# A change to a kernel

A Trainium2 kernel in raw Bass. Each change is traced through the code before it is run; then its result is given, and at the end why.

## The inputs

From the reference program:

~~~python
D_MODEL = 1024
BATCH = 1
SEQ = 512
DEPTH = 1
D_CONV = 1024
CONV_WIDTH = 31
RWKV_HEAD = 64
RWKV_HEADS = D_MODEL // RWKV_HEAD
D_RWKV = RWKV_HEADS * RWKV_HEAD
DECAY_LORA = 64
AAA_LORA = 64
TS_WIDTH = 3 * D_RWKV + DECAY_LORA + AAA_LORA
SPLITS = (D_CONV, 2 * D_CONV, 3 * D_CONV, 3 * D_CONV + TS_WIDTH, 3 * D_CONV + TS_WIDTH + D_RWKV, 3 * D_CONV + TS_WIDTH + D_RWKV + D_MODEL)
D_IN = 3 * D_CONV + TS_WIDTH + D_RWKV + 2 * D_MODEL
RWKV_SPLITS = (D_RWKV, 2 * D_RWKV, 3 * D_RWKV, 3 * D_RWKV + DECAY_LORA)
RMS_EPS = 1e-6
LN_EPS = 1e-5
GN_EPS = 64e-5
L2_EPS = 1e-12
DEPTH_2 = 2
CHUNK = 64
N_META = 16
Q_BLOCK = 128
N_A = max(1, DEPTH_2 // 2)
N_B = DEPTH_2 - N_A
N_HEADS = 8
A_HEAD_DIM = D_MODEL // N_HEADS
A_KV_HEADS = 2
IDX_HEADS = 8
IDX_DIM = 64
TOPK_MAX = 256
A_Q = N_HEADS * A_HEAD_DIM
A_KV = A_KV_HEADS * A_HEAD_DIM
A_IDXQ = IDX_HEADS * IDX_DIM
A_IN = A_Q + 2 * A_KV + A_IDXQ + IDX_DIM + IDX_HEADS
B_HEAD_DIM = D_MODEL // (2 * N_HEADS)
def setup_inputs(seed=0):
    out = dict(first_inputs(seed))
    for name, value in second_inputs(seed + 1).items():
        if name != "x":
            out[name + "_2"] = value
    return out
def setup_inputs(seed=0):
    import zlib
    import numpy as np
    out = dict(_drawn_inputs(seed))
    spreads = {}
    factors = {'ada_b': 3.27,
     'conv_b': 7.898,
     'conv_ln_b': 8.0,
     'rwkv_w2': 7.831,
     'rwkv_a0': 3.773,
     'rwkv_gn_b': 7.48,
     'qn_a_2': 5.697,
     'kn_a_2': 5.196,
     'lam_q1_2': 4.857,
     'lam_k1_2': 4.694,
     'lam_q2_2': 6.633,
     'conv_b_2': 4.414,
     'kn_b_2': 3.287,
     'qn_b_2': 3.739,
     'subln_b_2': 2.695}
    for name, (base, spread) in spreads.items():
        noise = np.random.default_rng([zlib.crc32(name.encode()), seed]).standard_normal(out[name].shape)
        drawn = base * np.exp(spread * noise) if base else spread * noise
        out[name] = __import__('jax').numpy.asarray(drawn.astype(out[name].dtype))
    for name, factor in factors.items():
        out[name] = (out[name] * factor).astype(out[name].dtype)
    return out
~~~

## The kernel

This version passes the check below. Parts that the changes do not touch are left out, as marked.

~~~python
from contextlib import ExitStack
from itertools import chain
import math
import numpy as np
import concourse.bass as bass
from concourse import mybir
F32 = mybir.dt.float32
F32R = mybir.dt.float32r
ALU = mybir.AluOpType
ACT = mybir.ActivationFunctionType
P = 128
S = 512
# ... lines 13 to 40 left out
    at = 0
# ... lines 42 to 53 left out
CI, CONE, CBLK, CPAIR, CLEV = 0, 128, 256, 384, 512
# ... lines 55 to 116 left out
SIGNALS = {
    "sums": "x_sum mod_sum table mean_sum var_sum stats_sum meta_sum res_a_sum ffn0_sum res_b_sum",
    "unit": "unit",
    "pair_sums": "lora_w lora_a kk_sum square turned bonus MV_sum To_turned To_crossed W_sum X_sum XT_sum PQ_sum "
                 "Rp_sum KV_sum O_sum oc_sum gn_sum",
    "a_sums": "wi_turned index ka_sum va_turned qa_sum",
    "a_maps": "a_scores a_turned a_applied",
    "b_sums": "lam_sum kb_sum vb_turned qb_sum ob_sum",
    "b_maps": "b_scores b_turned b_applied",
# ... lines 126 to 132 stand in the diff
    "act_a_maps": "a_exp a_weights a_PT_act a_o oa_hi",
    "act_rows": "res_a_hi res_a_sq res_a_log res_a_rstd ffn0_hi ffn0_sq ffn0_log ffn0_rstd "
                "res_b_hi res_b_sq res_b_log res_b_rstd n2_hi",
    "act_ffn": "tap0 f_silu f_hi",
    "act_b": "lam_exp kb_sq kb_log kb_rs Vb qb_sq qb_log qb_rs",
    "act_b_maps": "b_exp b_scaled b_PT_act b_o ob_sq ob_log ob_rs ob_hi",
# ... lines 139 to 145 stand in the diff
    "dve_a_maps": "a_max a_neg a_inv a_PT oa",
    "dve_rows": "res_a1 res_a res_a_n res_a_squares ffn0 ffn0_n ffn0_squares res_b1 res_b res_b_n res_b_squares ffn1 n2",
    "dve_ffn": "U_zero U tap1 taps f_gated f0 f1",
# ... lines 149 to 161 left out
    def up(self, step, *key):
        name = SIGNAL_OF[step]
        n = self.n[name] = self.n.get(name, 0) + 1
        assert not self.known or self.value[(step, *key)] == n, (step, key)
        assert self.known or (step, *key) not in self.value, (step, key)
        self.value[(step, *key)] = n
        return self.sems[name], 1
    def at(self, step, *key):
        assert not self.known or (step, *key) in self.value, (step, key)
        return self.sems[SIGNAL_OF[step]], self.value.get((step, *key), 1)
# ... lines 172 to 174 left out
    def wait_ge(self, sem, value):
        if self.seen.get(id(sem), 0) < value:
            self.seen[id(sem)] = value
            self.engine.wait_ge(sem, value)
# ... lines 179 to 181 left out
def build(nc, wall, xT, vecs, consts, onehot, relt, lora, metaT, outT, gdram, odram):
    ctx = ExitStack()
    with ctx:
        tally = Tally(lambda name: ctx.enter_context(nc.semaphore("s_" + name)))
# ... lines 186 to 194 stand in the diff
        s_raw = [ctx.enter_context(nc.semaphore(f"s_raw{i}")) for i in range(NRAW)]
        s_ada = [ctx.enter_context(nc.semaphore(f"s_ada{i}")) for i in range(16)]
        s_c, s_con, s_x, s_xb, s_tab, s_gd, s_lora, s_od, s_res, s_meta, s_tz, s_out = (
            ctx.enter_context(nc.semaphore(n)) for n in
            ("s_c", "s_con", "s_x", "s_xb", "s_tab", "s_gd", "s_lora", "s_od", "s_res", "s_meta", "s_tz", "s_out"))
        s_ol = [ctx.enter_context(nc.semaphore(n)) for n in ("s_ol0", "s_ol1")]
        cur = [0]
        def keep(name, cols, dt=F32, parts=P):
            t = sb(name, cur[0], cols, dt, parts)
            cur[0] += (cols * 4 + 31) // 32 * 32
            return t
        raw = [keep(f"raw{i}", SLOT) for i in range(NRAW)]
        whi = [keep(f"whi{i}", SLOT, F32R) for i in range(NSPL)]
        wlo = [keep(f"wlo{i}", SLOT, F32R) for i in range(NSPL)]
        vec = keep("vec", NV)
        con = keep("con", NC)
# ... lines 211 to 216 stand in the diff
        def col_of(name, j, n):
            return vec[:, VEC[name] + j:VEC[name] + j + n]
# ... lines 219 to 221 left out
        ident, ones, blk = cst(CI), cst(CONE), cst(CBLK)
        omu, ka1, kk256 = own[:, 0:25], own[:, 25:33], own[:, 33:41]
        hhi = grid(sb("hhi", top, 8 * S, F32R), 8)
        hlo = grid(sb("hlo", top + 16384, 8 * S, F32R), 8)
        u = grid(sb("u", top + 32768, 8 * 542), 8)
        uv = u[:, :, 30:542]
        z1 = top + 32768 + 8 * 542 * 4
        xt = grid(sb("xt", z1, 8 * S), 8)
# ... lines 230 to 245 left out
        def tmp(name, cols, parts=P):
            t = sb(name, m[0], cols, F32, parts)
            m[0] += cols * 4
            return t
# ... lines 250 to 257 left out
        vx1 = tmp("vx1", S)
        exi, exo, tB = grid(tmp("exi", 520), 8), tmp("exo", S), tmp("tB", S)
        AR = [tmp(f"AR{i}", 2 * S).rearrange("p (t a n) -> p t a n", t=4, a=2) for i in range(2)]
        Kf, Bf = tmp("Kf", S), tmp("Bf", S)
        Tt, Mt = (tmp(n, 1024).rearrange("p (g a n) -> p g a n", g=8, a=2) for n in ("Tt", "Mt"))
        Ktk, Btk, Vtk = (grid(tmp(n, S), 4) for n in ("Ktk", "Btk", "Vtk"))
        AM, PQ = parts(tmp("AM", 1024)), parts(tmp("PQ", 1024))
        To = [parts(tmp(f"To{i}", S)) for i in range(2)]
        X, XT, Wb = (parts(tmp(n, S)) for n in ("X", "XT", "Wb"))
# ... lines 267 to 272 stand in the diff
        lor, lw = tmp("lor", 1024), tmp("lw", S)
# ... lines 274 to 279 stand in the diff
        rowsof = [slice(0, 64), slice(64, 128)]
        def by4(ap):
# ... lines 282 to 284 left out
        def by_parity(ap):
            return ap.rearrange("p (t r n) -> p r t n", t=4, r=2)
        def two_banks(bb, lo):
            return PS[:, bb[0]:bb[1] + 1, lo:lo + 256].rearrange("p r (t n) -> p r t n", t=4)
        yhi = grid(sb("yhi", z1 + 4096, 8 * S, F32R), 8)
        ylo = grid(sb("ylo", z1 + 20480, 8 * S, F32R), 8)
        keep8 = grid(sb("keep8", z1 + 36864, 8 * S), 8)
        mm = grid(sb("mm", z1 + 53248, 8 * S), 8)
# ... lines 293 to 308 left out
        def blockmem(name, cols, dt=F32, parts=P):
# ... lines 310 to 378 left out
        for what, _, _, nk in units:
# ... lines 380 to 387 left out
        banks = {}
# ... lines 389 to 425 left out
        def tensor(e):
# ... lines 427 to 465 left out
            def x_sum():
                on.wait_ge(s_con, 16)
                on.wait_ge(*at("x_squares", 7))
                e.matmul(PS[:, 1, :], ones, acc0[:, :], start=True, stop=True).then_inc(*up("x_sum"))
# ... lines 470 to 494 left out
            def take(b, key, then):
# ... lines 496 to 498 left out
                banks[key] = b
# ... lines 500 to 505 left out
            def fill(j):
                for kind, p, n in fills(j):
                    b = made[0] % 2
                    made[0] += 1
                    on.wait_ge(*at(*left[b]))
# ... lines 511 to 516 stand in the diff
                b2 = bank(("a", j), ("aa", j))
                on.wait_ge(*at("lw"))
                e.matmul(PS[:, b, :], lor[0:64, j * P:(j + 1) * P], lw[0:64, :], start=True, stop=True).then_inc(*up("lora_w", j))
# ... lines 520 to 527 stand in the diff
                yield
            def core(j):
                ar = AR[j % 2]
                def turn(name, src, *then):
                    b = bank((name, j), *then)
                    for t in range(4):
                        q = e.transpose(PS[:, b, t * P:(t + 1) * P], src(t), ident)
# ... lines 535 to 577 left out
                turn("V", lambda t: vx[j % 2][:, t * P:(t + 1) * P], ("Vtk", j))
                on.wait_ge(*at("K", j))
                turn("K", lambda t: Kf[:, t * P:(t + 1) * P], ("Ktk", j))
                yield
                square(Kf, "Mt")
                yield
                b = bank(("XT", j), ("X", j, 0))
                on.wait_ge(*at("To_first", j))
                beside(b, lambda rows, g: To[0][rows, g, :], lambda rows, g: eye2[rows, :]).then_inc(*up("To_turned", j))
                bb = pair_of(("To", j), ("XT", j, 0))
                crossing(bb, lambda rows, g: eye2[rows, :], lambda rows, g: To[0][rows, g, :]).then_inc(*up("To_crossed", j))
                yield
# ... lines 590 to 597 stand in the diff
                    on.wait_ge(*at("To", j, lev))
                    on.wait_ge(*at("X", j, lev - 1))
                    crossing(bb, lambda rows, g: To[lev % 2][rows, g, :], lambda rows, g: X[rows, g, :]).then_inc(*up("W_sum", j, lev))
                    yield
                    if lev == 1:
                        bb = pair_of(("MV", j), ("MV", j))
                        on.wait_ge(*at("Mt", j, 1))
                        on.wait_ge(*at("Vtk", j))
                        crossing(bb, lambda rows, g: Mt[rows, g, 0, :],
                                 lambda rows, g: Vtk[rows, g % 4 ^ (rows.start // 64), 64 * (g // 4):64 * (g // 4) + 64]
                                 ).then_inc(*up("MV_sum", j))
# ... lines 609 to 615 stand in the diff
                        across((6, 7), 256, heads(Ktk), heads(Vtk), False)
                        yield
                    if lev < 5:
                        bb = pair_of(("X", j, lev), ("X", j, lev))
                    b2 = bank(("XT", j, lev), ("XT", j, lev))
                    on.wait_ge(*at("XT", j, lev - 1))
                    on.wait_ge(*at("W", j, lev))
                    if lev < 5:
                        crossing(bb, lambda rows, g: XT[rows, g, :], lambda rows, g: Wb[rows, g, :]).then_inc(*up("X_sum", j, lev))
                    beside(b2, lambda rows, g: Wb[rows, g, :], lambda rows, g: XT[rows, g, :]).then_inc(*up("XT_sum", j, lev))
                    yield
                bb = pair_of(("PQ", j), ("PQ", j), ("PQ_end", j))
                on.wait_ge(*at("MV", j))
                on.wait_ge(*at("XT", j, 5))
                crossing(bb, lambda rows, g: XT[rows, g, :], lambda rows, g: AM[rows, g, :], P).then_inc(*up("PQ_sum", j))
                yield
                bb = pair_of(("Rp", j), ("Ph", j))
                on.wait_ge(*at("PQ", j))
                on.wait_ge(*at("PQ_end", j))
                across(bb, 0, part(PQ, 0), steps_r(Tt))
                across(bb, 256, part(PQ, 0), heads(Btk), False).then_inc(*up("Rp_sum", j))
                yield
                across((6, 7), 0, part(PQ, 1), steps_r(Tt), False)
                across((6, 7), 256, heads(Btk), part(PQ, 1), False).then_inc(*up("KV_sum", j))
                yield
            def side(j):
                on.wait_ge(*at("Rp", j))
                on.wait_ge(*at("Ph", j))
                for c in range(1, 8):
                    o = 64 * (c // 2)
                    on.wait_ge(*at("S", j, c - 1))
                    if c < 7:
                        for rows in rowsof:
                            e.matmul(PS[rows, 6 + c % 2, 256 + o:320 + o], Ph[rows, c, :], Sc[rows, (c - 1) % 2, :],
                                     start=False, stop=True, skip_group_check=True)
                    for rows in rowsof:
                        q = e.matmul(PS[rows, 6 + c % 2, o:o + 64], Sc[rows, (c - 1) % 2, :], Rp[rows, c * 64:c * 64 + 64],
                                     start=False, stop=True, skip_group_check=True)
                    q.then_inc(*up("O_sum", j, c))
# ... lines 655 to 666 stand in the diff
            run(BEFORE, c=nothing(), s=nothing(), p=prep(0), f=fill(-1), t=nothing())
            for j in range(8):
                run(PERIOD, c=core(j), s=side(j - 1) if j else nothing(), p=prep(j + 1) if j < 7 else nothing(), f=fill(j),
# ... lines 670 to 673 left out
            for j in range(8):
# ... lines 675 to 681 left out
                if j == 5:
                    on.wait_ge(*at("oc", 7))
                    on.wait_ge(*at("conv_sum"))
                    e.matmul(PS[:, 6, :], ones, acc2[:, :], start=True, stop=True).then_inc(*up("mean_sum"))
            for j in range(8):
# ... lines 687 to 690 left out
                if j == 2:
                    on.wait_ge(*at("conv_sq", 7))
                    e.matmul(PS[:, 7, :], ones, acc1[:, :], start=True, stop=True).then_inc(*up("var_sum"))
# ... lines 694 to 922 left out
            def attend():
# ... lines 924 to 931 left out
                def scores(n, maps):
# ... lines 933 to 940 left out
                    for lo in range(0, w, m_):
                        hi_ = min(lo + m_, w)
# ... lines 943 to 1002 left out
        def scalar(e):
# ... lines 1004 to 1010 left out
            def act(out, src, func, **kw):
                if func in (ACT.Ln, ACT.Exp):
                    log_exp()
                elif func in (ACT.Sigmoid, ACT.Silu, ACT.Tanh):
                    table[0] = func
                return e.activation(out, src, func, **kw)
# ... lines 1017 to 1031 left out
            def power(dst, n, b, scale, eps, log, rsqrt):
                log_exp()
                dst = dst[:, T - n:T] if n > S else dst[:, 0:n]
                act(sv(dst, n), psv(n, b), ACT.Ln, scale=scale, bias=epscol[eps]).then_inc(*up(*log))
                on.wait_ge(*at(*log))
                act(dst, dst, ACT.Exp, scale=-0.5).then_inc(*up(*rsqrt))
            on.wait_ge(s_c, 16)
            act(sc, vec[:, VEC["c"]:VEC["c"] + 8], ACT.Silu).then_inc(*up("sc"))
            for k in range(8):
# ... lines 1041 to 1043 left out
                act(sq0[:, k % 2, :], xt[:, k, :], ACT.Square).then_inc(*up("x_sq", k))
# ... lines 1045 to 1047 left out
            for k in range(8):
                if k % 4 == 0:
                    on.wait_ge(*at("gs", k // 4))
                act(hhi[:, k, :], xt[:, k, :], ACT.Identity, bias=mod[:, k:k + 1],
                    scale=gs[:, k:k + 1]).then_inc(*up("h_hi", k))
# ... lines 1053 to 1064 left out
            def fill(j):
                for kind, p, n in fills(j):
# ... lines 1067 to 1071 left out
                    if kind in ("low", "mix"):
# ... lines 1073 to 1075 left out
                        if q == 2:
                            on.wait_ge(*at("low", 0, 0))
                            act(lw[0:64, :], lw[0:64, :], ACT.Tanh).then_inc(*up("lw"))
                        if q > 1:
                            on.wait_ge(*at(*shifts[q - 2]))
                        act(zs[q % 2][:, 1:S + 1], src, ACT.Identity,
                            scale=col("rwkv_mu", mu)).then_inc(*up("shifted", kind, p, n))
                    elif kind == "rog":
                        if p:
                            on.wait_ge(*at("os", p - 1))
                        act(og_[:, :], src, ACT.Silu).then_inc(*up("rog", p))
# ... lines 1087 to 1089 left out
                    else:
                        room = min(p, 3)
                        if room < 3:
                            on.wait_ge(*at("bonus", 6))
                            on.wait_ge(*at("bv", 6))
                            on.wait_ge(*at("K", 6))
                        else:
                            on.wait_ge(*at("rk", 7))
                            on.wait_ge(*at("K", 7))
                        act(sg8[:, p, :], src, ACT.Sigmoid).then_inc(*up("gate_sg", p))
                    yield
            def prep(j):
                dd = dds[j % 3]
                if j:
                    on.wait_ge(*at("K", j - 1))
# ... lines 1105 to 1110 stand in the diff
                on.wait_ge(*at("lora_a", j))
                act(aa[:, :], PS[:, banks["a", j], :], ACT.Sigmoid, bias=col("rwkv_a0", j)).then_inc(*up("aa", j))
                yield
# ... lines 1114 to 1119 stand in the diff
                on.wait_ge(*at("kk_log", j))
                act(tB[:, :], tB[:, :], ACT.Exp, scale=-0.5).then_inc(*up("kk_rs", j))
                yield
                on.wait_ge(*at("cs_mid", j))
                act(exi[:, :, 1:65], by8(cs[:, :]), ACT.Exp, scale=-DECAY)
                act(exi[:, :, 0:1], dd[:, 0:8].unsqueeze(2), ACT.Exp, scale=DECAY).then_inc(*up("exi", j))
                act(exo[:, :], cs[:, :], ACT.Exp, scale=DECAY).then_inc(*up("exo", j))
                act(dd[:, 16:24], dd[:, 16:24], ACT.Exp, scale=DECAY).then_inc(*up("D", j))
                yield
                yield
            def core(j):
# ... lines 1131 to 1136 stand in the diff
                turned("V", Vtk, "Vtk")
                turned("K", Ktk, "Ktk")
                yield
                yield
                yield
                turned("B", Btk, "Btk")
                on.wait_ge(*at("turned", "A", j))
                to, made_a = AM.rearrange("p (h t) n -> p t h n", h=2), PS[:, banks["A", j], :].rearrange("p (t h n) -> p t h n", t=4, h=2)
                for half, rows in enumerate(rowsof):
                    for r in range(2):
                        q = act(to[rows, r:4:2, :, 0:64], made_a[rowsof[r], r ^ half:4:2], ACT.Copy)
                q.then_inc(*up("Atk", j))
                yield
                for lev in range(1, 6):
                    on.wait_ge(*at("W_sum", j, lev))
                    act(by_bank(Wb), crossed_banks([banks["W", j, lev, r] for r in range(2)]), ACT.Copy).then_inc(*up("W", j, lev))
                    yield
                    if lev == 1:
                        on.wait_ge(*at("MV_sum", j))
                        act(by_bank(AM[:, :, 64:128]), crossed_banks([banks["MV", j, r] for r in range(2)]), ACT.Copy).then_inc(*up("MV", j))
# ... lines 1157 to 1161 left out
                act(PQ[:, 0:8:2, :], by4(PS[:, banks["PQ", j, 0], :]), ACT.Copy, scale=-1.0).then_inc(*up("PQ", j))
                act(PQ[:, 1:8:2, :], by4(PS[:, banks["PQ", j, 1], :]), ACT.Copy, scale=-1.0).then_inc(*up("PQ_end", j))
# ... lines 1164 to 1166 left out
                on.wait_ge(*at("D", j))
                state(j, 0)
                yield
            def state(j, c):
                act(Sc[:, c % 2, :], PS[:, 6 + c % 2, 256 + c // 2 * 64:320 + c // 2 * 64], ACT.Copy,
                    scale=dds[j % 3][:, 16 + c:17 + c]).then_inc(*up("S", j, c))
            def side(j):
                for c in range(1, 7):
                    on.wait_ge(*at("O_sum", j, c))
                    state(j, c)
# ... lines 1177 to 1186 stand in the diff
                yield
            for _ in fill(-2):
                pass
            run(BEFORE, c=nothing(), s=nothing(), p=prep(0), f=fill(-1), t=nothing())
            def cut_rows():
                for k in range(8):
                    if k == 0:
                        on.wait_ge(*at("Ph", 7))
                    if k < 7:
                        on.wait_ge(s_ol[k // 4], (64, 48)[k // 4])
                    else:
                        on.wait_ge(*at("os", 7))
                    act(yhi[:, k, :], keep8[:, k, :] if k < 7 else os_[:, :], ACT.Copy).then_inc(*up("y_hi", k))
# ... lines 1200 to 1204 left out
            def squares(*ks):
                for k in ks:
# ... lines 1207 to 1209 left out
                    act(t1b[:, k % 2, :], uv[:, k, :], ACT.Square).then_inc(*up("conv_square", k))
# ... lines 1211 to 1215 left out
            for j in range(8):
# ... lines 1217 to 1231 left out
                for k in {5: (0, 1, 2), 6: (3, 4), 7: (5, 6, 7)}.get(j, ()):
                    on.wait_ge(*at("conv_gated", k))
                    act(yhi[:, k, :], uv[:, k, :], ACT.Copy).then_inc(*up("y2_hi", k))
            h_last = count.next - 1
            for j in range(8):
# ... lines 1237 to 1240 left out
                act(mhi[:, j, :], mm[:, j, :], ACT.Copy).then_inc(*up("m_hi", j))
            for j in range(8):
# ... lines 1243 to 1246 left out
                act(Hx[:, j, :], x2[:, j, :], ACT.Copy, scale=col("final_g", j)).then_inc(*up("H0", j))
# ... lines 1248 to 1250 left out
                act(nhi[:, j, :], H[:, j, :], ACT.Copy, scale=col("ln_attn_g_2", j)).then_inc(*up("n0_hi", j))
# ... lines 1252 to 1254 left out
                act(sq3[:, 1, :], Hx[:, j, :], ACT.Square).then_inc(*up("x3_sq", j))
            act(sqm[:, :, :], H[:, :, 0:16], ACT.Square).then_inc(*up("meta_sq"))
# ... lines 1257 to 1530 left out
        def vector(e):
# ... lines 1532 to 1534 left out
            def gate_step(i):
                g, kp = units[i][1:3]
                on.wait_ge(*landed(i))
                for k in range(2):
# ... lines 1539 to 1542 left out
                    else:
                        on.wait_ge(*(at("gate_half", i) if k else at("ada_dve", i - 1 if units[i - 1][0] == "ada" else ada_unit[g, kp - 1])))
                        e.scalar_tensor_tensor(gates[g - 4], r, sck, gates[g - 4], ALU.mult,
                                               ALU.add).then_inc(*up(("gate_half", "ada_dve")[k], i))
            def ahead(upto):
                for i in count.ahead(upto):
                    if units[i][0] == "ada":
                        gate_step(i)
                    elif LO[i] == "lo_dve":
                        w = slice(0, units[i][3] * P)
                        on.wait_ge(*at("hi", i))
                        e.tensor_tensor(wlo[slot[i]][:, w], room_of(i)[:, w], whi[slot[i]][:, w].bitcast(F32),
                                        ALU.subtract).then_inc(*up("lo_dve", i))
# ... lines 1556 to 1562 left out
            def accumulate(k, src, dst, name, first_free=None):
                if k == 0:
                    e.tensor_copy(dst, src).then_inc(*up(name, k))
                else:
                    on.wait_ge(*at(name, k - 1))
                    e.tensor_tensor(dst, dst, src, ALU.add).then_inc(*up(name, k))
            def part_of(kp):
                i = ada_unit[BY_DVE, kp]
                on.wait_ge(*landed(i))
                for k in range(2):
# ... lines 1573 to 1578 left out
                    else:
                        on.wait_ge(*(at("mod_half", i) if k else at("ada_dve", ada_unit[BY_DVE, kp - 1])))
                        e.scalar_tensor_tensor(macc[:, :], r, sck, macc[:, :], ALU.mult, ALU.add).then_inc(*up(*name))
            def mod_end(g):
                on.wait_ge(*at("mod_sum", g))
                sums = PS[:, group_bank[g], 0:4]
                e.tensor_tensor(mod[:, 4 * g:4 * g + 4], sums, vec[:, VEC["ada_b"] + 4 * g:VEC["ada_b"] + 4 * g + 4],
                                ALU.add).then_inc(*up("mod", g))
            def h_half(r):
# ... lines 1588 to 1590 left out
                e.scalar_tensor_tensor(gs[:, 4 * r:4 * r + 4], mod[:, 8 + 4 * r:12 + 4 * r], 1.0, col_of("norm_g", 4 * r, 4),
                                       ALU.add, ALU.mult).then_inc(*up("gs", r))
                for k in range(4 * r, 4 * r + 4):
                    if k % 4 == 0:
                        on.wait_ge(*at("gs", r))
                    e.tensor_scalar(hg[:, k % 2, :], xt[:, k, :], gs[:, k:k + 1], mod[:, k:k + 1], ALU.mult,
                                    ALU.add).then_inc(*up("hg", k))
                    on.wait_ge(*at("hg", k))
                    on.wait_ge(*at("h_hi", k))
                    e.tensor_tensor(hlo[:, k, :], hg[:, k % 2, :], hhi[:, k, :].bitcast(F32), ALU.subtract).then_inc(*up("h", k))
# ... lines 1601 to 1614 left out
            count.next = count.done = 16
            h_half(0)
# ... lines 1617 to 1622 stand in the diff
            def convolution():
                for j in range(8):
# ... lines 1625 to 1629 left out
                    e.tensor_scalar(ca[0][:, :], u[:, j, 0:512], col("conv_k", j), col("conv_b", j), ALU.mult,
                                    ALU.add).then_inc(*up("tap", j, 0))
                    for w in range(1, 31):
                        out = ca[w % 2][:, :] if w < 30 else u[:, j, 30:542]
                        on.wait_ge(*at("tap", j, w - 1))
                        e.scalar_tensor_tensor(out, u[:, j, w:w + 512], col("conv_k", w * 8 + j), ca[(w - 1) % 2][:, :],
                                               ALU.mult, ALU.add).then_inc(*(up("tap", j, w) if w < 30 else up("conv", j)))
# ... lines 1637 to 1657 left out
            def fill(j):
                for kind, p, n in fills(j):
# ... lines 1660 to 1662 left out
                    if kind in ("low", "mix"):
                        mu = 24 if kind == "low" else 8 * n + p
                        dst = lw if kind == "low" else (rr, kx, vx)[n][p % 2]
                        q = shifts.index((kind, p, n))
                        on.wait_ge(*at("cols"))
                        on.wait_ge(*at("shifted", kind, p, n))
                        if p > 1:
                            on.wait_ge(*at(*(("bonus", p - 2), ("K", p - 2), ("turned", "V", p - 2))[n]))
                        e.scalar_tensor_tensor(dst[:, :], PS[:, k % 2, :], omu[:, mu:mu + 1], zs[q % 2][:, 0:S],
                                               ALU.mult, ALU.add).then_inc(*up(kind, p, n))
# ... lines 1673 to 1678 stand in the diff
                e.tensor_tensor_scan(cs[:, :], con[:, CSCAN:CSCAN + 512], s_w[:, :], 0.0, ALU.mult,
                                     ALU.add).then_inc(*up("cs", j))
# ... lines 1681 to 1684 left out
                on.wait_ge(*at("kk_sum", j))
                e.tensor_scalar(tB[:, :], PS[:, banks["kk", j], :], 65536.0 * 1e-24, None, ALU.max).then_inc(*up("kk_max", j))
                on.wait_ge(*at("dd", j))
                e.tensor_tensor(dd[:, 16:24], dd[:, 0:8], dd[:, 8:16], ALU.subtract).then_inc(*up("dd_gap", j))
                on.wait_ge(*at("dd_gap", j))
                e.tensor_tensor(dd[:, 16:23], dd[:, 16:23], dd[:, 1:8], ALU.subtract)
# ... lines 1691 to 1696 stand in the diff
                yield
                on.wait_ge(*at("kk", j))
                on.wait_ge(*at("exi", j))
                if j > 1:
                    on.wait_ge(*at("Rp", j - 2))
                def by_chunk(ap):
                    return ap.rearrange("p t (r n) -> p t r n", r=2)
                ex = exi.rearrange("p (t r) n -> p t r n", r=2)
                e.tensor_tensor(by_chunk(AR[j % 2][:, :, 0, :]), by_chunk(by4(kk[:, :])), ex[:, :, :, 0:64], ALU.mult).then_inc(*up("A", j))
                on.wait_ge(*at("aa", j))
                if j:
                    on.wait_ge(*at("turned", "B", j - 1))
                e.tensor_tensor(Bf[:, :], kk[:, :], aa[:, :], ALU.mult).then_inc(*up("b_raw", j))
                on.wait_ge(*at("b_raw", j))
                on.wait_ge(*at("exo", j))
                e.tensor_tensor(Bf[:, :], Bf[:, :], exo[:, :], ALU.mult).then_inc(*up("B", j))
# ... lines 1713 to 1715 left out
                e.tensor_tensor(Kf[:, :], k_[:, :], exo[:, :], ALU.mult).then_inc(*up("K", j))
                on.wait_ge(*at("R", j))
                e.scalar_tensor_tensor(r_[:, :], r_[:, :], col("rwkv_r_k", j), k_[:, :], ALU.mult,
                                       ALU.mult).then_inc(*up("rk", j))
                yield
            def core(j):
                pairmask = con[:, CPAIR:CPAIR + P].unsqueeze(1).broadcast_to([P, 4, P])
                def square(dst, out):
                    for g in range(2):
                        on.wait_ge(*at("square", out, j, g))
                        e.tensor_tensor(dst[:, 4 * g:4 * g + 4, :, :].rearrange("p g a n -> p g (a n)"),
                                        by4(PS[:, banks[out, j, g], :]), pairmask, ALU.mult).then_inc(*up(out, j, g))
                def off(lev):
                    mk = con[:, CLEV + 64 * lev:CLEV + 64 * lev + 64].unsqueeze(1).broadcast_to([P, 8, 64])
                    e.tensor_tensor(To[lev % 2][:, :, :], Tt[:, :, 0, :], mk, ALU.mult).then_inc(*up("To", j, lev))
# ... lines 1731 to 1734 left out
                square(Tt, "Tt")
                on.wait_ge(*at("Tt", j, 1))
# ... lines 1737 to 1742 stand in the diff
                yield
                on.wait_ge(*at("To_turned", j))
                e.tensor_tensor(X[:, :, :], eye8, by8(PS[:, banks["XT", j], :]), ALU.subtract).then_inc(*up("X", j, 0))
                on.wait_ge(*at("To_crossed", j))
                e.tensor_tensor(by_bank(XT), eye2.unsqueeze(1).unsqueeze(1).broadcast_to([P, 2, 4, 64]),
                                crossed_banks([banks["To", j, r] for r in range(2)]), ALU.subtract).then_inc(*up("XT", j, 0))
                yield
                on.wait_ge(*at("bonus", j))
                e.tensor_tensor(bv[j % 2][:, :], PS[:, banks["bonus", j], :], vx[j % 2][:, :], ALU.mult).then_inc(*up("bv", j))
                yield
                for lev in range(1, 6):
# ... lines 1754 to 1756 left out
                    if lev < 5:
# ... lines 1758 to 1760 left out
                        e.tensor_tensor(by_bank(X), by_bank(X), crossed_banks([banks["X", j, lev, r] for r in range(2)]),
                                        ALU.subtract).then_inc(*up("X", j, lev))
                    on.wait_ge(*at("XT_sum", j, lev))
                    e.tensor_tensor(XT[:, :, :], XT[:, :, :], by8(PS[:, banks["XT", j, lev], :]),
                                    ALU.subtract).then_inc(*up("XT", j, lev))
# ... lines 1766 to 1768 left out
                bb = [banks["Rp", j, n] for n in range(2)]
                e.tensor_tensor(by_parity(Rp[:, :]), two_banks(bb, 0), AR[j % 2][:, :, 1, :].rearrange("p t (r n) -> p r t n", r=2),
                                ALU.add).then_inc(*up("Rp", j))
                eye = eye2.unsqueeze(1).unsqueeze(1).broadcast_to([P, 2, 4, 64])
                e.tensor_tensor(Ph.rearrange("p (t r) n -> p r t n", r=2), two_banks(bb, 256), eye, ALU.add).then_inc(*up("Ph", j))
# ... lines 1774 to 1786 stand in the diff
                on.wait_ge(*at("gn_g", j))
                e.scalar_tensor_tensor(oc[:, :], oc[:, :], col("rwkv_gn_b", j), bv[j % 2][:, :], ALU.add,
                                       ALU.add).then_inc(*up("gn_b", j))
                on.wait_ge(*at("gn_b", j))
                on.wait_ge(*at("rog", j))
                if j:
                    on.wait_ge(s_od, 16 * j)
                e.tensor_tensor(os_[:, :], oc[:, :], og_[:, :], ALU.mult).then_inc(*up("os", j))
                yield
            for _ in fill(-2):
# ... lines 1797 to 1799 left out
            def cut_rows():
                for k in range(8):
                    on.wait_ge(*at("y_hi", k))
                    e.tensor_tensor(ylo[:, k, :], keep8[:, k, :] if k < 7 else os_[:, :], yhi[:, k, :].bitcast(F32),
                                    ALU.subtract).then_inc(*up("y", k))
# ... lines 1805 to 1809 left out
            def norm_steps():
                on.wait_ge(*at("conv", 7))
                e.tensor_tensor(acc2[:, :], uv[:, 0, :], uv[:, 1, :], ALU.add).then_inc(*up("conv_add", 1))
                for k in range(2, 8):
                    on.wait_ge(*at("conv_add", k - 1))
                    e.tensor_tensor(acc2[:, :], acc2[:, :], uv[:, k, :],
                                    ALU.add).then_inc(*(up("conv_add", k) if k < 7 else up("conv_sum")))
# ... lines 1817 to 1822 left out
                for k in range(8):
                    e.tensor_tensor(uv[:, k, :], uv[:, k, :], mean[:, :], ALU.subtract).then_inc(*up("conv_centred", k))
# ... lines 1825 to 1830 left out
            for j in range(8):
# ... lines 1832 to 1834 left out
                on.wait_ge(*at("gate_sg", j))
# ... lines 1836 to 1841 left out
            for j in range(8):
# ... lines 1843 to 1849 left out
                for k in {5: (0, 1, 2), 6: (3, 4), 7: (5, 6, 7)}.get(j, ()):
# ... lines 1851 to 1854 left out
                    e.tensor_tensor(ylo[:, k, :], uv[:, k, :], yhi[:, k, :].bitcast(F32), ALU.subtract).then_inc(*up("y2", k))
# ... lines 1856 to 2257 left out
        def gpsimd(e):
# ... lines 2259 to 2289 left out
            def made_a():
                while units[count.next][0] in ("a_in", "a_out"):
                    what, _, k0, nk = units[count.next]
# ... lines 2293 to 2429 left out
def lay_out(x):
# ... lines 2431 to 2449 left out
    cols = lambda a: np.asarray(a).reshape(-1, P).T
# ... lines 2451 to 2479 left out
~~~

## The check

Each version is built for the chip and then run in the instruction-level simulator with its race detector on. The run must end, and the outputs must be finite and agree with the reference within bounds. A version can fail by a data race, a semaphore race, a deadlock, NaN or inf, wrong values, a read of memory that it has not written, or a refusal by the build. The simulator fills memory that was never written with NaN and refuses most reads of bytes that still belong to an earlier tile.

## Change 1, to the kernel above

~~~diff
--- before.py
+++ after.py
@@ -126,7 +126,7 @@
     "hi": "hi",
     "act_start": "sc x_sq x_log x_rstd h_hi",
     "act_gate": "sg og gsig",
-    "act_pair": "shifted lw s_w aa kk_sq kk_log kk_rs k_scale exi exo D rog gate_sg Vtk Ktk Btk Atk MV W PQ PQ_end S oc gn_sq gn_log gn_rs",
+    "act_pair": "shifted lw s_w aa kk_sq kk_log kk_rs rk_hi gn_mean k_scale exi exo D rog gate_sg Vtk Ktk Btk Atk MV W PQ PQ_end S oc gn_sq gn_log gn_rs",
     "act_out": "y_hi conv_square conv_log conv_rstd conv_silu y2_hi m_hi",
     "act_norm": "H0 n0_hi x3_sq meta_sq stats_ln stats_log stats_rstd stats_first",
     "act_a": "ki wtok rel ka_sq ka_log ka_rs Vk qa_sq qa_log qa_rs",
@@ -139,7 +139,7 @@
     "lo_dve": "lo_dve gate_half ada_dve",
     "dve_start": "x_squares x_normed mod_half mod_part mod gsb gs hg h u",
     "dve_pair": "A R K To tap conv cols shift_zero low mix cs dd kk_max dd_gap cs_mid kk k_mod b_raw B rk "
-                "Tt Mt To_first bv X XT Rp Ph gn_mean gn_g gn_b os",
+                "Tt Mt To_first bv X XT Rp Ph kk_lo rk_lo oc_lo gn_lo gn_g gn_b os",
     "dve_out": "y mm conv_add conv_sum mean conv_centred conv_sq conv_normed conv_gated y2 gated mixed m x2",
     "dve_norm": "n0 x3_squares stats_0 stats_1 stats_meta",
     "dve_a": "ki_raw wi qi score ka_raw round above equal ranks picked ka va qa_raw qa",
@@ -186,9 +186,13 @@
         up, at = tally.up, tally.at
         base = 16512
         room = 229344
+        at_byte = {}
         def sb(name, off, cols, dt=F32, parts=P):
             assert base + off + cols * 4 <= room, (name, off + cols * 4)
+            at_byte[name] = off
             return nc.alloc_sbuf_tensor_at(name, [parts, cols], dt, offset=base + off)
+        def cut_of(name, cols):
+            return sb(name + "_cut", at_byte[name], cols, F32R)
         def grid(t, k):
             return t.rearrange("p (k n) -> p k n", k=k)
         PS = ctx.enter_context(nc.psum_tensor("PS", [P, 8, 512], F32))
@@ -211,6 +215,7 @@
         mod = keep("mod", 24)
         small = keep("small", 88)
         own = keep("own", 48)
+        onesr, blkr = keep("onesr", P, F32R), keep("blkr", P, F32R)
         top = cur[0]
         def col(name, j=0):
             return vec[:, VEC[name] + j:VEC[name] + j + 1]
@@ -267,6 +272,8 @@
         Rp, oc, og_, sqo, os_ = (tmp(n, S) for n in ("Rp", "oc", "og_", "sqo", "os"))
         bv = [tmp(f"bv{i}", S) for i in range(2)]
         Sc = grid(tmp("Sc", 128), 2)
+        centre = tmp("centre", P)
+        centre = cut_of("centre", P)
         assert m[0] <= z1 + 73728
         m[0] = z1 + 73728
         rr0, kx0, vx0, s_w, cs, aa, kk, tC = (tmp(n, S) for n in ("rr0", "kx0", "vx0", "s_w", "cs", "aa", "kk", "tC"))
@@ -274,6 +281,8 @@
         zs = [tmp(f"zs{i}", 520) for i in range(2)]
         rr, kx, vx = [rr0, tmp("rr1", S)], [kx0, tmp("kx1", S)], [vx0, vx1]
         Ph = grid(tmp("Ph", S), 8)
+        tB_cut, tC_cut, kk_cut, oc_cut, sqo_cut, Rp_cut = (cut_of(n, S) for n in ("tB", "tC", "kk", "oc", "sqo", "Rp"))
+        rr_cut = [cut_of(n, S) for n in ("rr0", "rr1")]
         dds = [small[:, 16:40], small[:, 40:64], small[:, 64:88]]
         eye2 = con[:, CEYE2:CEYE2 + 64]
         eye8 = eye2.unsqueeze(1).broadcast_to([P, 8, 64])
@@ -511,6 +520,9 @@
                     left[b] = {"low": ("low", 0, 0), "mix": ("mix", p, n), "rog": ("rog", p), "gate": ("gate_sg", p), "og": ("og", p)}[kind]
                     yield from product("w_in", hhi, hlo, halves(S, b))
                     yield
+            def head_sum(b, mat, hi_, lo_):
+                e.matmul(PS[:, b, :], mat, hi_[:, :], start=True, stop=False)
+                return e.matmul(PS[:, b, :], mat, lo_[:, :], start=False, stop=True)
             def prep(j):
                 on.wait_ge(s_lora, 16)
                 b = bank(("w", j), ("s_w", j))
@@ -520,8 +532,8 @@
                 e.matmul(PS[:, b2, :], lor[64:128, j * P:(j + 1) * P], lw[64:128, :], start=True, stop=True).then_inc(*up("lora_a", j))
                 yield
                 b = bank(("kk", j), ("kk_max", j))
-                on.wait_ge(*at("kk_sq", j))
-                e.matmul(PS[:, b, :], blk, tB[:, :], start=True, stop=True).then_inc(*up("kk_sum", j))
+                on.wait_ge(*at("kk_lo", j))
+                head_sum(b, blkr[:, :], tC_cut, tB_cut).then_inc(*up("kk_sum", j))
                 yield
                 yield
                 yield
@@ -590,8 +602,8 @@
                 turn("B", lambda t: Bf[:, t * P:(t + 1) * P], ("Btk", j))
                 turn("A", lambda t: ar[:, t, 0, :], ("Atk", j))
                 b = take(4, ("bonus", j), ("bv", j))
-                on.wait_ge(*at("rk", j))
-                e.matmul(PS[:, b, :], blk, rr[j % 2][:, :], start=True, stop=True).then_inc(*up("bonus", j))
+                on.wait_ge(*at("rk_lo", j))
+                head_sum(b, blkr[:, :], kk_cut, rr_cut[j % 2]).then_inc(*up("bonus", j))
                 yield
                 for lev in range(1, 6):
                     bb = pair_of(("W", j, lev), ("W", j, lev))
@@ -609,7 +621,7 @@
                         yield
                     if lev == 5:
                         if j:
-                            on.wait_ge(*at("oc", j - 1))
+                            on.wait_ge(*at("oc_lo", j - 1))
                             on.wait_ge(*at("S", j - 1, 6))
                         on.wait_ge(*at("Ktk", j))
                         across((6, 7), 0, heads(Vtk), steps_r(Mt))
@@ -655,12 +667,12 @@
                     yield
                 yield
                 b = bank(("gn_mean", j), ("gn_mean", j))
-                on.wait_ge(*at("oc", j))
-                e.matmul(PS[:, b, :], blk, oc[:, :], start=True, stop=True).then_inc(*up("oc_sum", j))
+                on.wait_ge(*at("oc_lo", j))
+                head_sum(b, centre[:, :], oc_cut, sqo_cut).then_inc(*up("oc_sum", j))
                 yield
                 b = bank(("gn_var", j), ("gn_log", j))
-                on.wait_ge(*at("gn_sq", j))
-                e.matmul(PS[:, b, :], blk, sqo[:, :], start=True, stop=True).then_inc(*up("gn_sum", j))
+                on.wait_ge(*at("gn_lo", j))
+                head_sum(b, blkr[:, :], Rp_cut, sqo_cut).then_inc(*up("gn_sum", j))
                 yield
             for _ in fill(-2):
                 pass
@@ -1105,6 +1117,7 @@
                     on.wait_ge(*at("rk", j - 1))
                 on.wait_ge(*at("cols"))
                 on.wait_ge(*at("mix", j, 1))
+                act(tC_cut[:, :], kx[j % 2][:, :], ACT.Square, scale=kk256[:, j:j + 1])
                 act(tB[:, :], kx[j % 2][:, :], ACT.Square, scale=kk256[:, j:j + 1]).then_inc(*up("kk_sq", j))
                 on.wait_ge(*at("lora_w", j))
                 act(s_w[:, :], PS[:, banks["w", j], :], ACT.Sigmoid, bias=col("rwkv_w0", j)).then_inc(*up("s_w", j))
@@ -1114,6 +1127,7 @@
                 yield
                 log_exp()
                 on.wait_ge(*at("aa", j))
+                on.wait_ge(*at("kk_sum", j))
                 act(tC[:, :], aa[:, :], ACT.Identity, scale=col("rwkv_k_a", j), bias=ka1[:, j:j + 1]).then_inc(*up("k_scale", j))
                 on.wait_ge(*at("kk_max", j))
                 act(tB[:, :], tB[:, :], ACT.Ln).then_inc(*up("kk_log", j))
@@ -1131,6 +1145,8 @@
                 def turned(name, dst, step):
                     on.wait_ge(*at("turned", name, j))
                     act(dst[:, :, :], by4(PS[:, banks[name, j], :]), ACT.Copy).then_inc(*up(step, j))
+                on.wait_ge(*at("rk", j))
+                act(kk_cut[:, :], rr[j % 2][:, :], ACT.Copy).then_inc(*up("rk_hi", j))
                 yield
                 if j:
                     on.wait_ge(*at("KV_sum", j - 1))
@@ -1177,10 +1193,13 @@
                     yield
                 yield
                 on.wait_ge(*at("O_sum", j, 7))
-                act(by_parity(oc[:, :]), two_banks((6, 7), 0), ACT.Copy).then_inc(*up("oc", j))
-                yield
-                on.wait_ge(*at("gn_mean", j))
-                act(sqo[:, :], oc[:, :], ACT.Square).then_inc(*up("gn_sq", j))
+                act(by_parity(oc_cut[:, :]), two_banks((6, 7), 0), ACT.Copy).then_inc(*up("oc", j))
+                yield
+                on.wait_ge(*at("oc_sum", j))
+                centred = PS[:, banks["gn_mean", j], :]
+                act(Rp_cut[:, :], centred, ACT.Square)
+                act(sqo[:, :], centred, ACT.Square).then_inc(*up("gn_sq", j))
+                act(oc[:, :], centred, ACT.Copy).then_inc(*up("gn_mean", j))
                 yield
                 on.wait_ge(*at("gn_sum", j))
                 power(sqo, S, banks["gn_var", j], 1.0 / 64, 64e-5, ("gn_log", j), ("gn_rs", j))
@@ -1617,6 +1636,10 @@
             ahead(17)
             h_half(1)
             vm, ve = VEC["rwkv_mu"], VEC["rwkv_k_a"]
+            on.wait_ge(s_con, 16)
+            e.scalar_tensor_tensor(centre[:, :], blk, -1.0 / 64, ident, ALU.mult, ALU.add)
+            e.tensor_copy(onesr[:, :], ones)
+            e.tensor_copy(blkr[:, :], blk)
             e.tensor_scalar(omu, vec[:, vm:vm + 25], -1.0, 1.0, ALU.mult, ALU.add)
             e.tensor_scalar(ka1, vec[:, ve:ve + 8], -1.0, 1.0, ALU.mult, ALU.add)
             e.tensor_scalar(kk256, vec[:, VEC["rwkv_k_k"]:VEC["rwkv_k_k"] + 8], 256.0, None, ALU.mult).then_inc(*up("cols"))
@@ -1673,6 +1696,8 @@
                     yield
             def prep(j):
                 dd, k_, r_ = dds[j % 3], kx[j % 2], rr[j % 2]
+                on.wait_ge(*at("kk_sq", j))
+                e.tensor_tensor(tB_cut[:, :], tB[:, :], tC_cut[:, :].bitcast(F32), ALU.subtract).then_inc(*up("kk_lo", j))
                 yield
                 c3 = by8(cs[:, :])
                 on.wait_ge(*at("s_w", j))
@@ -1691,6 +1716,8 @@
                 e.tensor_tensor(c3, c3, dd[:, 0:8].unsqueeze(2).broadcast_to([P, 8, C]), ALU.subtract).then_inc(*up("cs_mid", j))
                 yield
                 on.wait_ge(*at("kk_rs", j))
+                if j:
+                    on.wait_ge(*at("bonus", j - 1))
                 e.scalar_tensor_tensor(kk[:, :], k_[:, :], kk256[:, j:j + 1], tB[:, :], ALU.mult, ALU.mult).then_inc(*up("kk", j))
                 on.wait_ge(*at("k_scale", j))
                 e.tensor_tensor(k_[:, :], k_[:, :], tC[:, :], ALU.mult).then_inc(*up("k_mod", j))
@@ -1737,6 +1764,8 @@
                 e.tensor_tensor(To[0][:, :, :], Tt[:, :, 0, :], con[:, CLEV:CLEV + 64].unsqueeze(1).broadcast_to([P, 8, 64]),
                                 ALU.mult).then_inc(*up("To_first", j))
                 yield
+                on.wait_ge(*at("rk_hi", j))
+                e.tensor_tensor(rr_cut[j % 2][:, :], rr[j % 2][:, :], kk_cut[:, :].bitcast(F32), ALU.subtract).then_inc(*up("rk_lo", j))
                 off(1)
                 yield
                 square(Mt, "Mt")
@@ -1774,13 +1803,17 @@
                 yield
                 yield
             def side(j):
-                for _ in range(8):
-                    yield
-                on.wait_ge(*at("oc_sum", j))
-                e.scalar_tensor_tensor(oc[:, :], PS[:, banks["gn_mean", j], :], -1.0 / 64, oc[:, :], ALU.mult,
-                                       ALU.add).then_inc(*up("gn_mean", j))
-                yield
-                yield
+                for _ in range(7):
+                    yield
+                on.wait_ge(*at("oc", j))
+                e.tensor_tensor(by_parity(sqo_cut[:, :]), two_banks((6, 7), 0), by_parity(oc_cut[:, :].bitcast(F32)),
+                                ALU.subtract).then_inc(*up("oc_lo", j))
+                yield
+                on.wait_ge(*at("gn_sq", j))
+                e.tensor_tensor(sqo_cut[:, :], sqo[:, :], Rp_cut[:, :].bitcast(F32), ALU.subtract).then_inc(*up("gn_lo", j))
+                yield
+                yield
+                on.wait_ge(*at("gn_mean", j))
                 on.wait_ge(*at("gn_rs", j))
                 e.scalar_tensor_tensor(oc[:, :], oc[:, :], col("rwkv_gn_g", j), sqo[:, :], ALU.mult,
                                        ALU.mult).then_inc(*up("gn_g", j))
~~~

### Trace

1. Hunks in order.
 - SIGNALS: `rk_hi` and `gn_mean` join `act_pair`; `kk_lo rk_lo oc_lo gn_lo` join `dve_pair`, which loses `gn_mean`.
 - `sb` records offsets; `cut_of` makes an F32R alias of a named buffer.
 - `onesr`, `blkr`: 512 bytes each in the kept area. `centre`: 512 bytes in the temporary area, plus its alias.
 - Aliases of tB, tC, kk, oc, sqo, Rp, rr0, rr1.
 - PE: `head_sum` (two matmuls, one bank) for kk_sum, bonus, oc_sum, gn_sum; level 5 waits `oc_lo`.
 - ScalarE: a second square into `tC_cut`; a `kk_sum` wait before `k_scale`; `rk_hi`; `oc` into `oc_cut`; squares and a copy from the centred bank.
 - VectorE: writes `centre`, `onesr`, `blkr`; `kk_lo`, `rk_lo`, `oc_lo`, `gn_lo`; a `bonus` wait before `kk`; one yield fewer at the start of `side`.

2. Names and counts. Each step must be raised on the engine of its group. `gn_mean` is now raised only by `act(oc[:, :], centred, ACT.Copy)`, on ScalarE, in `act_pair`. The four `_lo` steps are raised on VectorE. Each name stands once, so each semaphore is still counted up by one queue.

3. Constants. Are `blkr` and `centre` written before PE reads them? VectorE waits `s_con` for 16, writes all three, then raises `cols`. PE's first use, kk_sum(0), waits `kk_lo(0)`, later on VectorE; the Trainium skill's PSUM page states that VectorE's queue is strict FIFO. `centre` = ident − blk/64, entries 63/64 and −1/64, short binary fractions that lose nothing. `onesr` is written and not read here. Whether a start-up buffer overlies `centre` stands in left-out lines.

4. kk path, j = 0. ScalarE writes `tC_cut`, then `tB`, and raises `kk_sq`. VectorE waits it and writes `tB_cut = tB - tC_cut` in place, element by element. PE waits `kk_lo` and adds hi and lo with start on the first and stop on the second. `kk_max` overwrites tB after `kk_sum`. Could `k_scale` overwrite tC under PE's read? `on.wait_ge(*at("kk_sum", j))` stands before it. For j = 1 and 7, the tC write follows the wait on `K(j-1)`, which VectorE raises after `k_mod(j-1)`, the last reader of tC.

5. Does VectorE's new first prep wait form a cycle? `kk_lo(j)` needs `kk_sq(j)`, which needs `mix(j,1)`, written by VectorE's own `fill`. ScalarE already needs that mix in its own first prep step, after its matching `shifted` step in `fill`. With the engines running the same PERIOD, VectorE's mix stands ahead of the new wait too. PERIOD is left out, so this is as far as it goes.

6. kk as the hi half of rk. `rk_hi(j)` waits `rk(j)`; on VectorE `rk` comes after `A`, `b_raw` and `K`, so the product's readers of kk are done. `rk_lo(j)` waits `rk_hi` and rewrites rr in place. PE's bonus waits `rk_lo`. The next `kk(j+1)` waits `bonus(j)`. rr is rewritten by a mix that already waits `bonus(p-2)`.

7. Could that new `bonus(j-1)` wait hang? Prep(j)'s next VectorE step already waits `turned B(j-1)`, raised in the same PE core step as bonus. The new wait sits one prep step earlier, while PE's bonus needs VectorE's `rk_lo(j-1)`, emitted with `off(1)` early in core, and the evacuations that free its banks. The relative slots are in left-out PERIOD. No printed line makes a cycle.

8. Gate overlay. Gates with p ≥ 3 wait `rk(7)` and `K(7)` only; p = 0 to 2 wait users of rr0, vx0, kx0, so `sg8` may lie over rr0, kx0, vx0, s_w, cs, aa, kk, tC, with row 6 on kk. Does ScalarE's sigmoid for p = 6 hit `kk_cut` before bonus(7) reads it? That sigmoid follows a gate product on PE. If that product is issued after bonus(7), its signal covers the read, since the skill's TensorE page says MATMULs complete in program order; bonus(7) in turn waited `rk_lo(7)`. `fills` and `sg8` are left out. Gate 6 is the seventh of eight and bonus comes before the five levels of core(7), so order is plausible; it remains the least visible spot.

9. Side, j = 0. ScalarE's six loop yields and one more put `oc` at step 8; VectorE's seven yields put `oc_lo` at step 8; PE's eight put `oc_sum` at 9, where ScalarE then squares and VectorE makes `gn_lo`; PE's `gn_sum` is at 10 and `gn_g` at 11, as before. The chain only goes forward.

10. Side buffers. `sqo_cut` first holds the lo of oc; ScalarE rewrites sqo, oc and Rp only after `oc_sum`, and PE by then has finished O_sum, the reader of Rp. `gn_lo` rewrites sqo in place before `gn_sum`; `power` rewrites sqo after it. Does Rp(j+1) on VectorE overwrite `Rp_cut` under `gn_sum(j)`? VectorE's gn_g(j) waits `gn_rs(j)`, behind gn_sum; PE's side step 10 also stands well ahead of the Rp matmuls after five levels, subject to PERIOD.

11. Banks 6 and 7. VectorE now reads them after ScalarE. The next opening write at level 5 waits `oc_lo(j-1)`. The later `mean_sum` waits `oc(7)` and `conv_sum`, a VectorE step after oc_lo(7). The centred bank is read by ScalarE alone and released by `gn_mean`, its third read.

12. Values and operands. hi + lo restores the full sum; centred = oc − mean; its squares scaled by 1/64 give the variance. Both operands of every new matmul are F32R, written by engines as F32R. Growth is 1536 bytes; the totals cannot be formed.

13. Weighing. No fault follows from a printed line. The riskiest new access is the reuse of kk as `kk_cut`; `on.wait_ge(*at("bonus", j - 1))` closes it for the next product, and PE order plausibly closes it for gate 6. A hang through that wait, or a space refusal, stays possible in left-out lines. The forecast is a pass.

Verdict before the run: it passes the check (chance of passing: 73 in 100).

### Result

The version passed the check.

## Why change 1 passed

A near version read memory that it had not written, or went out of bounds:

~~~text
RuntimeError: Attempt to read data for sbuf tensor tC_135 (id: 92) accessed memory that's potentially conflicting with
  - tC_cut_144 (line 193, 
~~~

From that version to this one:

~~~diff
--- before.py
+++ after.py
@@ -1698,5 +1698,5 @@
                 dd, k_, r_ = dds[j % 3], kx[j % 2], rr[j % 2]
                 on.wait_ge(*at("kk_sq", j))
-                e.tensor_tensor(tB_cut[:, :], tB[:, :], tC[:, :], ALU.subtract).then_inc(*up("kk_lo", j))
+                e.tensor_tensor(tB_cut[:, :], tB[:, :], tC_cut[:, :].bitcast(F32), ALU.subtract).then_inc(*up("kk_lo", j))
                 yield
                 c3 = by8(cs[:, :])
@@ -1766,5 +1766,5 @@
                 yield
                 on.wait_ge(*at("rk_hi", j))
-                e.tensor_tensor(rr_cut[j % 2][:, :], rr[j % 2][:, :], kk[:, :], ALU.subtract).then_inc(*up("rk_lo", j))
+                e.tensor_tensor(rr_cut[j % 2][:, :], rr[j % 2][:, :], kk_cut[:, :].bitcast(F32), ALU.subtract).then_inc(*up("rk_lo", j))
                 off(1)
                 yield
@@ -1807,8 +1807,9 @@
                     yield
                 on.wait_ge(*at("oc", j))
-                e.tensor_tensor(by_parity(sqo_cut[:, :]), two_banks((6, 7), 0), by_parity(oc[:, :]), ALU.subtract).then_inc(*up("oc_lo", j))
+                e.tensor_tensor(by_parity(sqo_cut[:, :]), two_banks((6, 7), 0), by_parity(oc_cut[:, :].bitcast(F32)),
+                                ALU.subtract).then_inc(*up("oc_lo", j))
                 yield
                 on.wait_ge(*at("gn_sq", j))
-                e.tensor_tensor(sqo_cut[:, :], sqo[:, :], Rp[:, :], ALU.subtract).then_inc(*up("gn_lo", j))
+                e.tensor_tensor(sqo_cut[:, :], sqo[:, :], Rp_cut[:, :].bitcast(F32), ALU.subtract).then_inc(*up("gn_lo", j))
                 yield
                 yield
~~~

The easiest break is a cut alias read under the wrong name. `cut_of` places a second tensor on the bytes of tC, kk, oc, Rp, sqo, tB and rr. ScalarE writes the high half as `tC_cut`; the near version's `kk_lo` then read `tC[:, :]`. The message, a refused read of `tC_135` "potentially conflicting with" `tC_cut_144`, fits that line; it names both tensors but not the reading instruction, and that line holds the only read of `tC` that the repair changes. Three other reads in the near version have the same form: `kk` in `rk_lo`, `oc` in `oc_lo`, `Rp` in `gn_lo`. They were not run past the first stop.

The passing version reads each through its writer's name, as in `tC_cut[:, :].bitcast(F32)`. Where a plain name is read again, it has been written again first: `k_scale` writes `tC` before `k_mod`, `kk_max` writes `tB`, `gn_mean` writes `oc`, and the second square writes `sqo` before `gn_lo` and `Ln` before `gn_g`.

The rule comes from the message and the check's description: the simulator refuses most reads under one tensor of bytes last written under another. The semaphores on these pairs (`kk_sq`, `rk_hi`, `oc`, `gn_sq`) are the same in both versions. The message is about names and shows no stale value; the chip was not run.

The trace in hindsight. Step 4 came nearest to the deciding place, the subtraction `tB_cut = tB - tC_cut`, but it treated only order and in-place writing. No step asked whether tC, kk, oc and Rp are read under the name that wrote them, so the bitcast reads went unnoticed, and step 13 ranked the reuse of kk for its timing instead.

The counts hold: 1536 bytes of growth, and side steps 8, 9, 10 and 11. Steps 3, 5, 7, 8 and 10 rested partly on left-out lines (PERIOD, `fills`, `sg8`, the start-up overlays). The pass settles the doubt of a space refusal, and in the simulator the doubts of a hang at the `bonus` wait and of the overlay of gate 6 on kk.

To carry over. When a change lays a second tensor of another dtype over an existing buffer, list for every read the tensor name that last wrote those bytes, and check that the read uses that name (with a bitcast) or that the plain name was written again first.
